# A change to a kernel

A Trainium2 kernel in raw Bass. Each change is traced through the code before it is run; then its result is given, and at the end why.

## The inputs

From the reference program:

~~~python
D_MODEL = 1024
BATCH = 1
SEQ = 1024
DEPTH = 1
HEAD_DIM = 64
RET_HEADS = 8
NSA_Q_HEADS = 8
NSA_KV_HEADS = 2
NSA_GROUP = NSA_Q_HEADS // NSA_KV_HEADS
RET_WIDTH = RET_HEADS * HEAD_DIM
NSA_WIDTH = NSA_Q_HEADS * HEAD_DIM
MIX_WIDTH = RET_WIDTH + NSA_WIDTH
KV_WIDTH = NSA_KV_HEADS * HEAD_DIM
RET_CHUNK = 128
RET_THETA = 10000.0
ROPE_THETA = 500000.0
ROPE_DIM = HEAD_DIM // 4
CMP_BLOCK = 32
CMP_STRIDE = 16
CMP_HIDDEN = 256
SEL_BLOCK = 64
SEL_TOPK = 16
WINDOW = 512
NSA_QBLOCK = 64
N_BRANCH = 3
D_FF = 2816
CONV_WIDTH = 3
PLE_DIM = 256
EPS = 1e-6
IN_SIZES = [RET_WIDTH, RET_WIDTH, RET_WIDTH, RET_WIDTH,
            NSA_WIDTH,
            KV_WIDTH, KV_WIDTH, KV_WIDTH, KV_WIDTH, KV_WIDTH, KV_WIDTH,
            NSA_Q_HEADS * N_BRANCH]
IN_WIDTH = int(sum(IN_SIZES))
IN_SPLITS = [int(v) for v in np.cumsum(IN_SIZES)[:-1]]
kernel_name = 'hymba_retnet_nsa_convffn_ple'
_drawn_inputs = setup_inputs
def setup_inputs(seed: int = 0) -> dict:
    key = jax.random.key(seed)
    ks = jax.random.split(key, 24)
    nrm = lambda k, shape, s: jax.random.normal(k, shape, jnp.float32) * s
    L = DEPTH
    inp = {}
    inp['x'] = nrm(ks[0], (BATCH, SEQ, D_MODEL), 1.0)
    inp['p'] = nrm(ks[1], (DEPTH, BATCH, SEQ, PLE_DIM), 1.0)
    offset = jax.random.randint(ks[2], (BATCH, 1), 0, 4096, dtype=jnp.int32)
    inp['positions'] = offset + jnp.arange(SEQ, dtype=jnp.int32)[None, :]
    inp['norm_mix_w'] = 1.0 + nrm(ks[3], (L, D_MODEL), 0.02)
    inp['w_in'] = nrm(ks[4], (L, D_MODEL, IN_WIDTH), D_MODEL ** -0.5)
    inp['ret_gn_w'] = 1.0 + nrm(ks[5], (L, RET_WIDTH), 0.02)
    inp['cmp_pos'] = nrm(ks[6], (L, CMP_BLOCK, HEAD_DIM), 0.02)
    inp['cmp_k_w1'] = nrm(ks[7], (L, CMP_BLOCK * HEAD_DIM, CMP_HIDDEN), (CMP_BLOCK * HEAD_DIM) ** -0.5)
    inp['cmp_k_w2'] = nrm(ks[8], (L, CMP_HIDDEN, HEAD_DIM), CMP_HIDDEN ** -0.5)
    inp['cmp_v_w1'] = nrm(ks[9], (L, CMP_BLOCK * HEAD_DIM, CMP_HIDDEN), (CMP_BLOCK * HEAD_DIM) ** -0.5)
    inp['cmp_v_w2'] = nrm(ks[10], (L, CMP_HIDDEN, HEAD_DIM), CMP_HIDDEN ** -0.5)
    inp['w_out'] = nrm(ks[11], (L, MIX_WIDTH, D_MODEL), MIX_WIDTH ** -0.5)
    inp['norm_ffn_w'] = 1.0 + nrm(ks[12], (L, D_MODEL), 0.02)
    inp['ffn_w_up'] = nrm(ks[13], (L, D_MODEL, 2 * D_FF), D_MODEL ** -0.5)
    inp['ffn_conv_w'] = nrm(ks[14], (L, CONV_WIDTH, D_FF), CONV_WIDTH ** -0.5)
    inp['ffn_conv_b'] = nrm(ks[15], (L, D_FF), 0.01)
    inp['ffn_w_down'] = nrm(ks[16], (L, D_FF, D_MODEL), D_FF ** -0.5)
    inp['ple_w'] = nrm(ks[17], (L, PLE_DIM, D_MODEL), PLE_DIM ** -0.5)
    inp['ple_gate_w'] = nrm(ks[18], (L, D_MODEL, D_MODEL), D_MODEL ** -0.5)
    inp['final_norm_w'] = 1.0 + nrm(ks[19], (D_MODEL,), 0.02)
    return inp
def setup_inputs(seed=0):
    import zlib
    import numpy as np
    out = dict(_drawn_inputs(seed))
    spreads = {}
    factors = {'norm_mix_w': 3.512,
     'ret_gn_w': 6.956,
     'cmp_pos': 57.99,
     'norm_ffn_w': 11.945,
     'ffn_conv_b': 32.301,
     'final_norm_w': 22.845,
     'p': 8.0,
     'ple_w': 8.0,
     'ple_gate_w': 8.0}
    for name, (base, spread) in spreads.items():
        noise = np.random.default_rng([zlib.crc32(name.encode()), seed]).standard_normal(out[name].shape)
        drawn = base * np.exp(spread * noise) if base else spread * noise
        out[name] = __import__('jax').numpy.asarray(drawn.astype(out[name].dtype))
    for name, factor in factors.items():
        out[name] = (out[name] * factor).astype(out[name].dtype)
    return out
~~~

## The kernel

This version passes the check below. Parts that the changes do not touch are left out, as marked.

~~~python
from contextlib import ExitStack
import numpy as np
import concourse.bass as bass
from concourse import mybir
ALU = mybir.AluOpType
ACT = mybir.ActivationFunctionType
AX_X = mybir.AxisListType.X
F32 = mybir.dt.float32
F32R = mybir.dt.float32r
BF16 = mybir.dt.bfloat16
I32 = mybir.dt.int32
P = 128
S = 1024
D = 1024
NT = S // P
NK = D // P
HD = 64
# ... lines 18 to 20 left out
RG = QH // G
CMP_BLOCK, CMP_STRIDE, CMP_HID = 32, 16, 256
NCMP = (S - CMP_BLOCK) // CMP_STRIDE + 1
CJ = CMP_BLOCK // 2
WIN_T = 4
# ... lines 26 to 30 left out
SCALE = HD ** -0.5
MASKED = -1e30
FLOOR = -1e29
# ... lines 34 to 52 left out
def constants():
# ... lines 54 to 58 left out
    n = np.arange(NCMP)[None, None, :]
    t = np.arange(NT)[None, :, None] * P + np.arange(P)[:, None, None]
    cm = np.zeros((P, NT, HD))
    cm[:, :, :NCMP] = np.where(n * CMP_STRIDE + CMP_BLOCK - 1 <= t, 0.0, MASKED)
# ... lines 63 to 69 left out
    for at, half, theta in ((0, ROPE_R, 10000.0), (ROPE_R, ROPE_N, 500000.0)):
# ... lines 71 to 83 left out
        self.nc, self.at = nc, at
    def put(self, name, shape, dt):
        size = {BF16: 2}.get(dt, 4) * int(np.prod(shape[1:]))
        t = self.nc.alloc_sbuf_tensor_at(name, shape, dt, offset=self.at)
        self.at += (size + 127) // 128 * 128
        return t
def build(nc, xt, x, pt, pos, cst_d, wmix_d, wffn_d, gnw, w_in, cpos, ck_w1, ck_w2, cv_w1, cv_w2,
# ... lines 91 to 94 left out
    with ctx:
# ... lines 96 to 99 left out
        ps = ctx.enter_context(nc.psum_tensor("ps", [P, 8, 512], F32))
# ... lines 101 to 118 left out
        NST = 3
# ... lines 120 to 149 left out
        osq = r.put("osq", [P, RH, HD], F32)
        oout = r.put("oout", [P, RH, HD], F32)
        gst = r.put("gst", [P, 4, RH], F32)
        r = Region(nc, ret_at)
        xraw = r.put("xraw", [P, NK, S], F32)
        xsq = r.put("xsq", [P, 2, CH], F32)
        xacc = r.put("xacc", [P, S], F32)
        assert r.at <= r1.at + 44 * 1024
        r = Region(nc, ret_at)
        posi = nc.alloc_sbuf_tensor_at("posi", [P, NT], I32, offset=r1.at + 44 * 1024)
        ang_r = Region(nc, r1.at + 44 * 1024 + 64)
        posf = ang_r.put("posf", [P, NT], F32)
        ang = ang_r.put("ang", [P, NT, NA], F32)
        turns = ang_r.put("turns", [P, NT, NA], F32)
        red = ang_r.put("red", [P, NT, NA], F32)
        red2 = ang_r.put("red2", [P, NT, NA], F32)
        ones = ang_r.put("ones", [P, 1], F32)
        a = Region(nc, START)
        nsah = a.put("nsah", [P, 4, S], F32R)
        nsal = a.put("nsal", [P, 4, S], F32R)
        reth = a.put("reth", [P, 4, S], F32R)
        retl = a.put("retl", [P, 4, S], F32R)
        OUT_AT = a.at
        aks = a.put("aks", [P, 2, G, S], F32R)
        akx = a.put("akx", [P, 2, G, S], F32R)
        av2 = a.put("av2", [P, 2, NT, G, 2 * HD], F32R)
        cks = a.put("cks", [P, G * NCMP + 2], F32R)
        ckx = a.put("ckx", [P, G * NCMP + 2], F32R)
        cv2 = a.put("cv2", [NCMP, G, 2 * HD], F32R)
        aro = a.put("aro", [P, 2, RH * HD], F32)
        PROB_AT = a.at
        NPR = S + (WIN_T + 1) * P + HD
        prob = a.put("prob", [P, 2, RG, NPR], F32)
        NPT = 2
        pth = a.put("pth", [P, NPT, 512], F32R)
        ptl = a.put("ptl", [P, NPT, 512], F32R)
        NPW = 2
        ptw = a.put("ptw", [P, NPW, 512], F32)
        aqr = a.put("aqr", [P, 2, RG * HD], F32)
        aq2 = a.put("aq2", [P, RG, 2, HD], F32R)
        aqt = a.put("aqt", [P, 2, 512], F32R)
        comb = a.put("comb", [P, 2, 2 * P], F32)
        nb = a.put("nb", [P, 4], F32)
        den = a.put("den", [P, 4, 2], F32)
# ... lines 194 to 199 stand in the diff
        assert q2_at + NT * 4 * P * 4 <= vh_at and ret_at + NT * 2 * P * 4 <= q2_at
        b = Region(nc, q2_at + NT * 4 * P * 4)
        kspl = b.put("kspl", [P, 2, NT, G, 2, HD], F32R)
        b = Region(nc, START)
        cw1 = b.put("cw1", [P, 2, CJ, CMP_HID], F32)
        cb = b.put("cb", [P, 2, CJ, G * NCMP], F32)
        chidT = b.put("chidT", [P, 2, 2, G * NCMP], F32)
        cw2 = b.put("cw2", [P, 2, 2, HD], F32)
        cposb = b.put("cposb", [P, CJ], F32)
        c2 = b.put("c2", [G * NCMP, 2 * HD], F32R)
        o = Region(nc, OUT_AT)
        h = o.put("h", [P, NT, D], F32)
        LATE_AT = o.at
        NOW = NK
        OW_PLACE = (3, 4, 5, 0, 1, 2, 6, 7)
        owh, owl, owraw = [], [], []
        for i in range(NOW):
            o = Region(nc, LATE_AT + OW_PLACE[i] * 8 * CH * 2)
            owh.append(o.put(f"owh{i}", [P, 2, CH], F32R))
            owraw.append(nc.alloc_sbuf_tensor_at(f"owraw{i}", [P, 2, CH], F32, offset=o.at))
            owl.append(o.put(f"owl{i}", [P, 2, CH], F32R))
        OW_END = LATE_AT + NOW * 8 * CH * 2
        assert PROB_AT <= LATE_AT + 3 * 8 * CH * 2 and LATE_AT + 6 * 8 * CH * 2 <= PROB_AT + RG * NPR * 4
        f = Region(nc, START)
        hth = f.put("hth", [P, NK, S], F32R)
        htl = f.put("htl", [P, NK, S], F32R)
        assert f.at == OUT_AT
        f = Region(nc, LATE_AT)
        WU1_AT = f.at
        wuh1 = f.put("wuh1", [P, NK, 2 * P], F32R)
        wul1 = f.put("wul1", [P, NK, 2 * P], F32R)
        WD_AT = f.at
        wdraw = f.put("wdraw", [P, D], F32)
        wdh = f.put("wdh", [P, 2, D], F32R)
        wdl = f.put("wdl", [P, 2, D], F32R)
        taps = f.put("taps", [P, 2, 4], F32)
        GATE_AT = f.at
        gate = f.put("gate", [P, S + 2], F32)
        act_ = f.put("act_", [P, S], F32)
        FFA_AT = f.at
        ffa = f.put("ffa", [P, S], F32)
        ffh = f.put("ffh", [P, 2, S], F32R)
        ffl = f.put("ffl", [P, 2, S], F32R)
        assert f.at >= OW_END
# ... lines 244 to 296 left out
        q2h_done, q2l_done, k2h_done, k2l_done = sem("q2h_done"), sem("q2l_done"), sem("k2h_done"), sem("k2l_done")
# ... lines 298 to 305 left out
        reto_s = sem("reto_s")
        NS = NCH * NT
        DVE_CH, ACT_CH = (0, 1, 4, 5), (2, 3, 6)
        def dve_steps(s):
            return sum(u // NT in DVE_CH for u in range(s))
        def act_steps(s):
            return sum(u // NT in ACT_CH for u in range(s))
        def copy_steps(s):
            return sum(u // NT in (4, 5) for u in range(s))
        def stored(eng, s):
            eng.wait_ge(store_s[s % NST], 16 * (s // NST + 1))
        WIDE = NT
        def proj_bank(s):
            return s % WIDE if s < 2 * NT else s % 2
        def freed_step(s):
            return s - WIDE if s < 2 * NT + 2 else s - 2
        AHEAD = RR
        def slice_at(s, k):
            c, t = divmod(s, NT)
            if c == 0:
                return NK + AHEAD + t if k == 3 and t < NK - AHEAD else None
            if c + 1 < NCH:
                late = RW - NK
                if t < late and k == 3:
                    return NT * (c + 1) + t
                if t == NT - 1 and 2 <= k < 2 + NT - late:
                    return NT * (c + 1) + late + k - 2
            return None
        RET0 = 21 * NK
        RSLOTS = 32
        def ret_slots(s, k, table):
            m = s * NK + k - RET0
            for r in (m // RSLOTS - 1, m // RSLOTS):
                if 0 <= r < NT:
                    for fn, args in table.get(m - RSLOTS * r, ()):
                        fn(r, *args)
        kraw_in, vraw_in, cpos_in, comp_in = sem("kraw_in"), sem("vraw_in"), sem("cpos_in"), sems("comp_in", 2)
        kt_done, cb_done, hid_done, gelu_done = sem("kt_done"), sem("cb_done"), sem("hid_done"), sem("gelu_done")
        ck_done, ckh_done, ckl_done, ckt_done, cks_done, ckx_done = (
            sem("ck_done"), sem("ckh_done"), sem("ckl_done"), sem("ckt_done"), sem("cks_done"), sem("ckx_done"))
        kh_done, kl_done, kk_done, aks_done, akx_done, akx2_done = (
            sem("kh_done"), sem("kl_done"), sem("kk_done"), sem("aks_done"), sem("akx_done"), sem("akx2_done"))
        aqr_in, aro_in = sems("aqr_in", 2), sems("aro_in", 2)
        aqh_done, aql_done = sem("aqh_done"), sem("aql_done")
# ... lines 350 to 355 stand in the diff
        hsq_done, hms_done, hrs_done, hs_done = sem("hsq_done"), sem("hms_done"), sem("hrs_done"), sem("hs_done")
        ht_full, ht_h, ht_l = sem("ht_full"), sem("ht_h"), sem("ht_l")
        wu_in, wd_in, taps_in = sems("wu_in", 2), sem("wd_in"), sems("taps_in", 2)
        wuh_done, wul_done, wdh_done, wdl_done = sem("wuh_done"), sem("wul_done"), sem("wdh_done"), sem("wdl_done")
        up_g, up_v, gate_ev, tap_done, conv_done, silu_done = (
            sem("up_g"), sem("up_v"), sem("gate_ev"), sem("tap_done"), sem("conv_done"), sem("silu_done"))
        ffa_done, ffh_done, ffl_done, dn_done, dn_add = sem("ffa_done"), sem("ffh_done"), sem("ffl_done"), sem("dn_done"), sem("dn_add")
        conv_mid = sem("conv_mid")
        gwh_done, gwl_done = sem("gwh_done"), sem("gwl_done")
        pw_in, pe_in, PART0, gw_in, GW0 = comp_in[0], comp_in[1], 32, xt_in, 48
        gt_full, gt_h, gt_l = sem("gt_full"), sem("gt_h"), sem("gt_l")
        pg_done, sig_done, pmul_done, pg_add = sem("pg_done"), sem("sig_done"), sem("pmul_done"), sem("pg_add")
        fsq_done, FSQ0, fms_done, FMS0 = sq_done, 2 * NK, ms_done, 2
        frs_done, fin_done = sem("frs_done"), sem("fin_done")
        out_s = sems("out_s", 2)
        NV = NT * G
        def key_tiles(v):
            t = v // G
            w0 = max(0, t - WIN_T)
            return ([(0, j, j * P, P) for j in range(t + 1)]
                    + [(1, j, S + (j - w0) * P, P) for j in range(w0, t + 1)]
                    + [(2, 0, S + (WIN_T + 1) * P, NCMP)])
        def plan_attention():
            per = 2 * RG
            slots = [[] for _ in range(per * (NV + 1) + 3)]
            for v in range(NV):
                base = per * (v + 1) + 1
                tail = []
                if v % 2 == 0:
                    tail.append(("turn_ret", v // 2))
                n = len(key_tiles(v))
                for j in range(n + 2):
                    if j < n:
                        tail.append(("turn_p", v, j))
                    if j >= 2:
                        tail.append(("output", v, j - 2))
                for x, st in enumerate(tail):
                    slots[base + per * x // len(tail)].append(st)
                slots[base + per - 1].append(("sum", v))
                slots[base + per].append(("combine", v))
                if v + 1 < NV:
                    slots[per * v].append(("split_q", v + 1))
                    slots[per * v + RG].append(("turn_q", v + 1))
            return slots
# ... lines 400 to 444 left out
        def bc(ap, shape):
            return ap.to_broadcast(shape)
        block = ctx.enter_context(nc.Block())
        @block.sync
        def _(sp):
# ... lines 450 to 526 left out
            def ffn_load(f, u, q, first):
                for i in range(2):
                    if first:
                        sp.wait_ge(exp_done, 2 * RG * NV)
# ... lines 531 to 621 left out
        def _(act):
# ... lines 623 to 650 left out
            def evac(s):
# ... lines 652 to 658 left out
                src, dst, by = ps[:, proj_bank(s), :], stage[:, s % NST, :], rstd[:, t:t + 1]
                if c in (4, 5):
                    nc.scalar.activation(dst, src, ACT.Copy, scale=by).then_inc(copy_ev, 1)
                elif c == 2:
                    nc.scalar.activation(dst, src, ACT.Copy, scale=by).then_inc(act_ev, 1)
                elif c == 3:
                    nc.scalar.activation(dst, src, ACT.Silu, scale=by).then_inc(act_ev, 1)
                else:
                    nc.scalar.activation(dst[:, 0:2 * P], src[:, 0:2 * P], ACT.Copy, scale=by)
                    nc.scalar.activation(gates[:, t].rearrange("p a b -> p (a b)"), src[:, 2 * P:2 * P + 3 * QH],
# ... lines 669 to 671 left out
            def q_high(r):
# ... lines 673 to 675 left out
                nc.scalar.activation(q2[:, :, 0], heads(0), ACT.Copy).then_inc(q2h_done, 1)
            def k_high(r):
# ... lines 678 to 680 left out
                nc.scalar.activation(k2[:, :, 0], heads(1), ACT.Copy).then_inc(k2h_done, 1)
# ... lines 682 to 687 left out
            def kd_high(r):
# ... lines 689 to 693 left out
                nc.scalar.activation(kdh[:], bc(kd[:].rearrange("p a (o d) -> p a o d", o=1), [P, RH, 2, HD]),
# ... lines 695 to 741 left out
                nc.scalar.activation(kspl[:, i, :, :, 0], gd(kraw[:, :, 1 + i]), ACT.Copy).then_inc(kh_done, 1)
            for e in range(8):
                br, g_, q4 = e // 4, e // 2 % 2, e % 2
                act.wait_ge(kk_done, e + 1)
                nc.scalar.activation(aks[:, br, g_, q4 * 512:(q4 + 1) * 512], ps[:, 4 + e % 2, :], ACT.Copy).then_inc(aks_done, 1)
                act.wait_ge(aks_done, e + 1)
                nc.scalar.activation(akx[HD:P, br, g_, q4 * 512:(q4 + 1) * 512],
                                     aks[0:HD, br, g_, q4 * 512:(q4 + 1) * 512].bitcast(F32), ACT.Copy).then_inc(akx_done, 1)
            act.wait_ge(vraw_in, 16)
            for i in range(2):
                nc.scalar.activation(av2[:, i, :, :, 0:HD], gd(vraw[:, :, i]), ACT.Copy).then_inc(kh_done, 1)
            for i in range(2):
                act.wait_ge(hid_done, i + 1)
                nc.scalar.activation(chidT[:, i].rearrange("p b n -> p (b n)"), ps[:, 6 + i, 0:2 * G * NCMP], ACT.Gelu_apprx_tanh) \
                    .then_inc(gelu_done, 1)
            act.wait_ge(ck_done, 1)
            nc.scalar.activation(c2[:, 0:HD], ps[0:G * NCMP, 1, 0:HD], ACT.Copy)
            nc.scalar.activation(cv2[:, :, 0:HD], ps[0:NCMP, 1, P:2 * P].rearrange("p (g d) -> p g d", g=G), ACT.Copy) \
                .then_inc(ckh_done, 1)
            act.wait_ge(cks_done, 1)
            nc.scalar.activation(ckx[HD:P], cks[0:HD].bitcast(F32), ACT.Copy)
            nc.scalar.activation(ckx[0:HD], cks[HD:P].bitcast(F32), ACT.Copy).then_inc(ckx_done, 1)
            def q_split_high(st):
                v = st[1]
                act.wait_ge(aqr_in[v % 2], 16 * (v // 2 + 1))
                if v:
                    act.wait_ge(tr_full, turns_of["turn_q", v - 1] + 1)
                nc.scalar.activation(aq2[:, :, 0], aqr[:, v % 2].rearrange("p (r d) -> p r d", r=RG), ACT.Copy,
                                     scale=SCALE).then_inc(aqh_done, 1)
            def q_turned(st):
                v = st[1]
                act.wait_ge(tr_full, turns_of[st] + 1)
                if v >= 2:
                    act.wait_ge(qk_done, 2 * RG * (v - 1))
                nc.scalar.activation(aqt[:, v % 2], ps[:, turn_bank(st), :], ACT.Copy).then_inc(tr_h, 1)
            def exponentials(v, i):
                n, t = 2 * RG * v + i, v // G
                r_, br = divmod(i, 2)
                act.wait_ge(nb_done, n + 1)
                if v >= 2:
                    act.wait_ge(tr_full, turns_of["turn_p", v - 2, len(key_tiles(v - 2)) - 1] + 1)
                s_, pr = ps[:, 2 * br:2 * br + 2, :].rearrange("p a n -> p (a n)"), prob[:, v % 2, r_]
                m, q = n % 4, n // 2 % 4
                if br == 0:
                    nc.scalar.activation(pr[:, 0:(t + 1) * P], s_[:, 0:(t + 1) * P], ACT.Exp, bias=nb[:, m:m + 1],
# ... lines 787 to 802 stand in the diff
                act.wait_ge(tr_full, turns_of[st] + 1)
                if freed_by[st]:
                    act.wait_ge(pv_done, freed_by[st])
                to = ptw[0:w, at] if whole(st) else pth[0:w, at]
                nc.scalar.activation(to, ps[0:w, turn_bank(st), :], ACT.Copy).then_inc(tr_h, 1)
            def ret_high(st):
                t = st[1]
                act.wait_ge(tr_full, turns_of[st] + 1)
                nc.scalar.activation(reth[:, :, t * P:(t + 1) * P], ps[:, turn_bank(st), :].rearrange("p (k n) -> p k n", k=4),
                                     ACT.Copy).then_inc(tr_h, 1)
            def ow_high(i):
                ow_in(act, i)
                nc.scalar.activation(owh[i][:], owraw[i][:], ACT.Copy).then_inc(owh_done, 1)
            def swap(st):
                v = st[1]
                act.wait_ge(pv_done, outs_of[v, len(key_tiles(v)) - 1] + 1)
                if v:
                    act.wait_ge(csum_done, v)
                o_ = ps[:, 7, :].rearrange("p (a b n) -> p a b n", a=2, b=2)
                c_ = comb[:, 0].rearrange("p (a n) -> p a n", a=2)
                nc.scalar.activation(c_[0:HD], o_[HD:P, :, 0], ACT.Copy)
                nc.scalar.activation(c_[HD:P], o_[0:HD, :, 1], ACT.Copy).then_inc(swap_done, 1)
            def nsa_high(st):
                v = st[1]
                t, g_ = divmod(v, G)
                act.wait_ge(csum_done, v + 1)
                nc.scalar.activation(nsah[:, 2 * g_:2 * g_ + 2, t * P:(t + 1) * P],
                                     comb[:, 1].rearrange("p (a n) -> p a n", a=2), ACT.Copy).then_inc(nsah_done, 1)
            q_split_high(("split_q", 0))
            q_turned(("turn_q", 0))
            for n, slot in enumerate(slots):
                for st in slot:
                    {"split_q": q_split_high, "turn_q": q_turned, "turn_p": p_high, "turn_ret": ret_high,
                     "sum": swap, "combine": nsa_high}.get(st[0], skip)(st)
                if n < 2 * RG * NV:
                    exponentials(*divmod(n, 2 * RG))
                if n in OW_SLOTS:
                    ow_high(OW_SLOTS[n])
            def h_square(t):
                act.wait_ge(op_add, UNITS.index((t, 1)) + 1)
                if t >= 2:
                    act.wait_ge(ht_full, 2 * (t - 2) + 2)
                nc.scalar.activation(hs[:, t % 2], h[:, t], ACT.Square, accum_out=hst[:, 0, t:t + 1]).then_inc(hsq_done, 1)
            def ht_high(t):
# ... lines 847 to 879 left out
            def ffn_act(f, u, q, first, last=False):
# ... lines 881 to 894 left out
                nc.scalar.activation(act_[:], gate[:, 2:S + 2], ACT.Identity, scale=taps[:, u, 2:3],
                                     bias=taps[:, u, 3:4]).then_inc(tap_done, 1)
# ... lines 897 to 923 left out
            def square_out(n):
                t, half = divmod(n, 2)
                act.wait_ge(pg_add, n + 1)
                nc.scalar.activation(sqj[:, n % 2], h[:, t, half * CH:(half + 1) * CH], ACT.Square, scale=1.0 / 32,
                                     accum_out=fst[:, half, t:t + 1]).then_inc(fsq_done, 1)
# ... lines 929 to 946 left out
        def _(pe):
# ... lines 948 to 999 left out
            def scores(r, f, heads):
# ... lines 1001 to 1051 left out
            for f in range(2):
                for at, fn in ((4, turn_q), (5, turn_k)):
                    table[13 * f + at].append((fn, (f,)))
                for at, fn in ((9, scores), (11, cross)):
# ... lines 1056 to 1092 left out
                if e >= 2:
                    pe.wait_ge(aks_done, e - 1)
                for i in range(4):
                    mm = transpose_r(ps[:, 4 + e % 2, i * P:(i + 1) * P],
                                     kspl[:, br, 4 * q4 + i, g_].rearrange("p a d -> p (a d)"))
                mm.then_inc(kk_done, 1)
            for i in range(2):
                pe.wait_ge(comp_in[i], 32)
                pe.wait_ge(cb_done, i + 1)
                for half in range(2):
                    for j in range(CJ):
                        mm = nc.tensor.matmul(ps[:, 6 + i, half * G * NCMP:(half + 1) * G * NCMP],
                                              cw1[:, i, j, half * P:(half + 1) * P], cb[:, i, j],
                                              start=(j == 0), stop=(j == CJ - 1))
                mm.then_inc(hid_done, 1)
            pe.wait_ge(gelu_done, 2)
            for j in range(2):
                nc.tensor.matmul(ps[0:G * NCMP, 1, 0:HD], chidT[:, 0, j], cw2[:, 0, j], start=(j == 0), stop=(j == 1))
            for g_ in range(G):
                for j in range(2):
                    mm = nc.tensor.matmul(ps[0:NCMP, 1, P + g_ * HD:P + (g_ + 1) * HD],
                                          chidT[:, 1, j, g_ * NCMP:(g_ + 1) * NCMP], cw2[:, 1, j], start=(j == 0), stop=(j == 1))
            mm.then_inc(ck_done, 1)
            pe.wait_ge(ckl_done, 1)
            nc.tensor.transpose(ps[:, 2, 0:G * NCMP].bitcast(F32R), c2[:], ident_r[0:G * NCMP, 0:G * NCMP]).then_inc(ckt_done, 1)
            pe.wait_ge(ckx_done, 1)
            pe.wait_ge(akx_done, 8)
            pe.wait_ge(akx2_done, 8)
            pe.wait_ge(kl_done, 4)
            def turn_free(st):
                n = turns_of[st] - NTR
                if n >= 0:
                    if turn_list[n][0] == "turn_q" or whole(turn_list[n]):
                        pe.wait_ge(tr_h, n + 1)
                    else:
                        pe.wait_ge(tr_l, low_of(n + 1))
            def q_turn(st):
                pe.wait_ge(aql_done, st[1] + 1)
                turn_free(st)
                for i in range(RG):
                    mm = transpose_r(ps[:, turn_bank(st), i * P:(i + 1) * P], aq2[:, i].rearrange("p a d -> p (a d)"))
                mm.then_inc(tr_full, 1)
            def qk(v, i):
                n, (t, g_), (r_, br) = 2 * RG * v + i, divmod(v, G), divmod(i, 2)
# ... lines 1137 to 1142 stand in the diff
                for c in range(0, width, 512):
                    w = min(512, width - c)
                    bank = 2 * br + c // 512
                    at = w0 * P + c
                    nc.tensor.matmul(ps[:, bank, 0:w], q_, aks[:, br, g_, at:at + w], start=True, stop=False)
                    masks = []
                    if br and t >= WIN_T and c == 0:
                        masks.append((0, far_b))
                    if c + w == width:
                        masks.append((w - P, diag_b))
                    mm = nc.tensor.matmul(ps[:, bank, 0:w], q_, akx[:, br, g_, at:at + w], start=False, stop=not masks)
                    for m, (off, mask) in enumerate(masks):
                        mm = nc.tensor.matmul(ps[:, bank, off:off + P], ident_b[:], mask, start=False, stop=(m == len(masks) - 1))
                if i == 1:
                    for head in range(RG):
                        qc = aqt[:, v % 2, head * P:(head + 1) * P]
                        sc_ = ps[:, 3, P + head * HD:P + (head + 1) * HD]
                        nc.tensor.matmul(sc_, qc, cks[:, g_ * NCMP:g_ * NCMP + HD], start=True, stop=False)
                        nc.tensor.matmul(sc_, qc, ckx[:, g_ * NCMP:g_ * NCMP + HD], start=False, stop=False)
                        mm = nc.tensor.matmul(sc_, ident_b[:], cmp_b[:, t], start=False, stop=True)
                mm.then_inc(qk_done, 1)
            def p_turn(st):
                v, j = st[1:]
                br, _, at, w = key_tiles(v)[j]
                pe.wait_ge(norm_done, 2 * RG * (v + 1) - (br == 0))
                turn_free(st)
                for r_ in range(RG):
                    mm = transpose_f(ps[0:w, turn_bank(st), r_ * P:(r_ + 1) * P], prob[:, v % 2, r_, at:at + w])
                mm.then_inc(tr_full, 1)
            def pv(st):
                v, j = st[1:]
                tiles = key_tiles(v)
                br, kt, _, w = tiles[j]
                turn, g_ = ("turn_p", v, j), v % G
                at = place_of[turn]
                if whole(turn):
                    pe.wait_ge(tr_h, turns_of[turn] + 1)
                else:
                    pe.wait_ge(tr_l, low_of(turns_of[turn] + 1))
                if j == 0 and v:
                    pe.wait_ge(csum_done, v)
                vals = cv2[:, g_] if br == 2 else av2[:, br, kt, g_]
                out_ = ps[:, 7, :]
                first, last = j == 0, j == len(tiles) - 1
# ... lines 1187 to 1228 left out
            pe.wait_ge(exp_done, 2 * RG * NV)
# ... lines 1230 to 1365 left out
        def _(dve):
            count = [0]
            def chain(ins):
                count[0] += 1
                ins.then_inc(dve_chain, 1)
                dve.wait_ge(dve_chain, count[0])
            def mark(ins):
                count[0] += 1
                ins.then_inc(dve_chain, 1)
                return count[0]
            chain(nc.vector.memset(ones[:], 1.0))
# ... lines 1377 to 1387 left out
            def add_squares(half, k):
# ... lines 1389 to 1393 left out
                else:
                    dve.wait_ge(acc_done, e)
                    nc.vector.tensor_tensor(xacc[:, tok], xacc[:, tok], xsq[:, e % 2], ALU.add).then_inc(acc_done, 1)
            def mean_square(half):
                tt = slice(half * NT // 2, (half + 1) * NT // 2)
                dve.wait_ge(ss_done, half + 1)
                nc.vector.tensor_scalar(ms[:, tt], ps[:, 6 + half, 0:NT // 2], 1.0 / D, EPS, ALU.mult, ALU.add).then_inc(ms_done, 1)
# ... lines 1401 to 1413 left out
            chain(nc.vector.tensor_copy(posf[:], posi[:]))
            chain(nc.vector.tensor_tensor(ang[:], bc(posf[:].rearrange("p (t o) -> p t o", o=1), [P, NT, NA]),
                                          bc(cst[:, C_INV:C_INV + NA].rearrange("p (o a) -> p o a", o=1), [P, NT, NA]),
                                          ALU.mult))
            chain(nc.vector.tensor_scalar(turns[:], ang[:], 1.0 / (2 * np.pi), MAGIC, ALU.mult, ALU.add))
            chain(nc.vector.tensor_scalar(turns[:], turns[:], -MAGIC, None, ALU.add))
            for part in two_pi_parts():
                chain(nc.vector.scalar_tensor_tensor(ang[:], turns[:], -part, ang[:], ALU.mult, ALU.add))
# ... lines 1422 to 1424 left out
            chain(nc.vector.scalar_tensor_tensor(red2[:], red[:], -1.0, red[:], ALU.mult, ALU.max))
            nc.vector.tensor_scalar(red2[:], red2[:], -1.0, np.pi / 2, ALU.mult, ALU.add).then_inc(red_done, 1)
            dve.wait_ge(rstd_done, 2)
            dve.wait_ge(sin_done, 2)
            for i in range(2):
                chain(nc.vector.tensor_tensor(tab[:, i], tab[:, i], bc(rstd[:].rearrange("p (t o) -> p t o", o=1), [P, NT, NA]),
                                              ALU.mult))
            chain(nc.vector.tensor_scalar(tab[:, 2:4], tab[:, 0:2], SCALE, None, ALU.mult))
            def rope(s, src, dst, heads, half, cs):
# ... lines 1434 to 1436 left out
                wide = lambda t: bc(t.rearrange("p (o a) -> p o a", o=1), shape)
                A = ropa[:, 0:n].rearrange("p (a b c) -> p a b c", b=2, c=half)
                B = ropb[:, 0:n].rearrange("p (a b c) -> p a b c", b=2, c=half)
                x1, x2 = src[:, :, 0:half], src[:, :, half:2 * half]
# ... lines 1441 to 1446 left out
                nc.vector.tensor_tensor(dst[:, :, half:2 * half], A[:, :, 1], B[:, :, 1], ALU.add).then_inc(dve_st, 1)
            def evac(s):
# ... lines 1449 to 1456 left out
                src, dst = ps[:, proj_bank(s), :], stage[:, s % NST, :]
                if c < 2:
                    v = lambda ap: ap.rearrange("p (a d) -> p a d", d=HD)
                    rope(s, v(src), v(dst), RH, ROPE_R, (tab[:, 2 * c, t, 0:ROPE_R], tab[:, 2 * c + 1, t, 0:ROPE_R]))
                else:
# ... lines 1462 to 1464 left out
                    rope(s, v(src), v(dst), n, ROPE_N, (tab[:, 0, t, ROPE_R:NA], tab[:, 1, t, ROPE_R:NA]))
            def heads(i):
                return rin[:, i].rearrange("p (a d) -> p a d", a=RH)
            def per_head(at, n=HD):
                return bc(cst[:, at:at + RH].rearrange("p (a o) -> p a o", o=1), [P, RH, n])
            def q_low(r):
                dve.wait_ge(q2h_done, r + 1)
                nc.vector.tensor_tensor(q2[:, :, 1], heads(0), q2[:, :, 0].bitcast(F32), ALU.subtract).then_inc(q2l_done, 1)
            def k_low(r):
                dve.wait_ge(k2h_done, r + 1)
# ... lines 1475 to 1483 left out
            def kd_low(r):
# ... lines 1485 to 1487 left out
                nc.vector.tensor_tensor(kdl[:], bc(kd[:].rearrange("p a (o d) -> p a o d", o=1), [P, RH, 2, HD]),
# ... lines 1489 to 1506 left out
            def state(r):
# ... lines 1508 to 1513 left out
                else:
                    dve.wait_ge(sl_done, r)
                    chain(nc.vector.tensor_tensor(stt[:], stf[:], per_head(C_CD), ALU.mult))
                    nc.vector.tensor_tensor(stf[:], stt[:], kv, ALU.add).then_inc(st_done, 1)
# ... lines 1518 to 1522 left out
            def o_read(r):
                dve.wait_ge(in_done, 2 * r + 2)
                intra = ps[:, 7, :].rearrange("p (a d) -> p a d", a=RH)
                if r:
                    dve.wait_ge(oout_done, r)
                    dve.wait_ge(cr_done, 2 * r)
                    chain(nc.vector.tensor_tensor(osq[:], ps[:, 6, :].rearrange("p (a d) -> p a d", a=RH),
                                                  per_head(C_QD), ALU.mult))
                    nc.vector.tensor_tensor(oc[:], osq[:], intra, ALU.add).then_inc(oread, 1)
                else:
                    nc.vector.tensor_copy(oc[:], intra).then_inc(oread, 1)
            def o_center(r):
                dve.wait_ge(oread, r + 1)
                chain(nc.vector.reduce_sum(gst[:, 0], oc[:], AX_X))
                chain(nc.vector.tensor_scalar(gst[:, 1], gst[:, 0], 1.0 / HD, None, ALU.mult))
                nc.vector.tensor_tensor(oc[:], oc[:], bc(gst[:, 1].rearrange("p (a o) -> p a o", o=1), [P, RH, HD]),
                                        ALU.subtract).then_inc(osub_done, 1)
            def o_var(r):
                dve.wait_ge(osq_done, r + 1)
                chain(nc.vector.reduce_sum(gst[:, 0], osq[:], AX_X))
                nc.vector.tensor_scalar(gst[:, 2], gst[:, 0], 1.0 / HD, EPS, ALU.mult, ALU.add).then_inc(var_done, 1)
            def o_out(r):
# ... lines 1545 to 1548 left out
                chain(nc.vector.tensor_tensor(oc[:], oc[:], bc(gst[:, 3].rearrange("p (a o) -> p a o", o=1), [P, RH, HD]),
                                              ALU.mult))
                chain(nc.vector.tensor_tensor(oc[:], oc[:], gnb[:].rearrange("p (a d) -> p a d", a=RH), ALU.mult))
# ... lines 1552 to 1574 left out
            dve.wait_ge(cpos_in, 16)
            for i in range(2):
                dve.wait_ge(kt_done, i + 1)
                for g_ in range(G):
                    src = ps[g_ * HD:(g_ + 1) * HD, 2 * i:2 * i + 2, :].rearrange("p a (m b c) -> p (a m) b c", b=8, c=2)
                    for par in range(2):
                        for q in range(2):
                            half = slice(par * HD, (par + 1) * HD)
                            ins = nc.vector.tensor_tensor(
                                cb[half, i, q * 8:(q + 1) * 8, g_ * NCMP:(g_ + 1) * NCMP],
                                src[:, q:q + NCMP, :, par].rearrange("p m b -> p b m"),
                                bc(cposb[half, q * 8:(q + 1) * 8].rearrange("p (b o) -> p b o", o=1), [HD, 8, NCMP]), ALU.add)
                ins.then_inc(cb_done, 1)
            for e in range(8):
                br, g_, q4 = e // 4, e // 2 % 2, e % 2
                dve.wait_ge(aks_done, e + 1)
                nc.vector.tensor_copy(akx[0:HD, br, g_, q4 * 512:(q4 + 1) * 512],
                                      aks[HD:P, br, g_, q4 * 512:(q4 + 1) * 512].bitcast(F32)).then_inc(akx2_done, 1)
            for i in range(2):
                dve.wait_ge(kh_done, 3 + i)
                low(av2[:, i, :, :, HD:], gd(vraw[:, :, i]), av2[:, i, :, :, 0:HD]).then_inc(kl_done, 1)
            dve.wait_ge(ckh_done, 1)
            low(c2[:, HD:], ps[0:G * NCMP, 1, 0:HD], c2[:, 0:HD])
            low(cv2[:, :, HD:], ps[0:NCMP, 1, P:2 * P].rearrange("p (g d) -> p g d", g=G), cv2[:, :, 0:HD]).then_inc(ckl_done, 1)
            dve.wait_ge(ckt_done, 1)
            nc.vector.memset(cks[:, G * NCMP:].bitcast(F32), 0.0)
            nc.vector.tensor_copy(cks[:, 0:G * NCMP], ps[:, 2, 0:G * NCMP]).then_inc(cks_done, 1)
            def q_split_low(st):
                v = st[1]
                dve.wait_ge(aqh_done, v + 1)
                nc.vector.scalar_tensor_tensor(aq2[:, :, 1], aqr[:, v % 2].rearrange("p (r d) -> p r d", r=RG), SCALE,
                                               aq2[:, :, 0].bitcast(F32), ALU.mult, ALU.subtract).then_inc(aql_done, 1)
            def row_max(v, i):
                n, t, br = 2 * RG * v + i, v // G, i % 2
                dve.wait_ge(qk_done, n + 1)
                m = n % 4
                s_ = ps[:, 2 * br:2 * br + 2, :].rearrange("p a n -> p (a n)")
                if br == 0:
                    nc.vector.reduce_max(nb[:, m:m + 1], s_[:, 0:(t + 1) * P], AX_X, negate=True).then_inc(nb_done, 1)
                    return
                w = (t - max(0, t - WIN_T) + 1) * P
                if i > 1:
                    nc.vector.reduce_max(nb[:, m:m + 1], s_[:, 0:w], AX_X, negate=True).then_inc(nb_done, 1)
                    return
# ... lines 1619 to 1627 stand in the diff
                return mark(nc.vector.reciprocal(rd[:, n % 4], den[:, n % 4]))
            def cmp_tiles(v):
                at = S + (WIN_T + 1) * P
# ... lines 1631 to 1636 stand in the diff
                dve.wait_ge(dve_chain, guarded)
                return mark(nc.vector.reciprocal(c_[:, C_RD], c_[:, C_DEN]))
            def cmp_scale(v, inverted):
                c_, (t, g_) = cmpst[:, v % 2], divmod(v, G)
                dve.wait_ge(dve_chain, inverted)
                return mark(nc.vector.tensor_tensor(c_[:, C_BY], c_[:, C_RD], gates[:, t, g_ * RG:(g_ + 1) * RG, 0], ALU.mult))
            def cmp_normalize(v, scaled):
                dve.wait_ge(dve_chain, scaled)
                by = bc(cmpst[:, v % 2, C_BY].rearrange("p (r o) -> p r o", o=1), [P, RG, NCMP])
                nc.vector.tensor_tensor(cmp_tiles(v), cmp_tiles(v), by, ALU.mult)
            def normalize_sel(v, r_, inverted):
                n, (t, g_) = RG * v + r_, divmod(v, G)
                hd = g_ * RG + r_
                dve.wait_ge(dve_chain, inverted)
                p_ = prob[:, v % 2, r_, 0:(t + 1) * P]
                nc.vector.tensor_scalar(p_, p_, rd[:, n % 4, 0:1], gates[:, t, hd, 1:2], ALU.mult, ALU.mult).then_inc(norm_done, 1)
            def normalize_win(v, r_):
                n, (t, g_) = RG * v + r_, divmod(v, G)
                hd = g_ * RG + r_
                p_ = prob[:, v % 2, r_, S:S + (t - max(0, t - WIN_T) + 1) * P]
                nc.vector.tensor_scalar(p_, p_, rd[:, n % 4, 1:2], gates[:, t, hd, 2:3], ALU.mult, ALU.mult).then_inc(norm_done, 1)
            def p_low(st):
                at = place_of[st]
                w = key_tiles(st[1])[st[2]][3]
                dve.wait_ge(tr_h, turns_of[st] + 1)
                low(ptl[0:w, at], ps[0:w, turn_bank(st), :], pth[0:w, at]).then_inc(tr_l, 1)
            def ret_low(st):
                t = st[1]
                dve.wait_ge(tr_h, turns_of[st] + 1)
                tok = slice(t * P, (t + 1) * P)
                low(retl[:, :, tok], ps[:, turn_bank(st), :].rearrange("p (k n) -> p k n", k=4), reth[:, :, tok]).then_inc(tr_l, 1)
            def add_parts(st):
                v = st[1]
                dve.wait_ge(swap_done, v + 1)
                if v:
                    dve.wait_ge(nsal_done, v)
                o_ = ps[:, 7, :].rearrange("p (a b n) -> p a b n", a=2, b=2)
                c_ = comb[:].rearrange("p c (a n) -> p c a n", a=2)
                nc.vector.tensor_tensor(c_[0:HD, 1], o_[0:HD, :, 0], c_[0:HD, 0], ALU.add)
                nc.vector.tensor_tensor(c_[HD:P, 1], o_[HD:P, :, 1], c_[HD:P, 0], ALU.add).then_inc(csum_done, 1)
            def nsa_low(st):
                v = st[1]
                t, g_ = divmod(v, G)
                c_ = comb[:].rearrange("p c (a n) -> p c a n", a=2)
                dve.wait_ge(nsah_done, v + 1)
                tok = slice(t * P, (t + 1) * P)
                low(nsal[:, 2 * g_:2 * g_ + 2, tok], c_[:, 1], nsah[:, 2 * g_:2 * g_ + 2, tok]).then_inc(nsal_done, 1)
# ... lines 1684 to 1687 left out
            for n, slot in enumerate(slots):
# ... lines 1689 to 1693 left out
                if n % 2 == 0 and due:
                    v_, head = divmod(behind, RG)
                    inverted = invert_sum(v_, head)
                    if head == 0:
# ... lines 1698 to 1700 left out
                if n % 2 == 0 and due:
                    normalize_sel(v_, head, inverted)
                    if head == 1:
                        cmp_normalize(v_, scaled)
                if n % 2 == 1 and due:
                    if head == 0:
                        turned = cmp_invert(v_, guarded)
                    normalize_win(v_, head)
                    if head == 0:
# ... lines 1710 to 1714 left out
            def stream_ms(t):
                dve.wait_ge(hsq_done, t + 1)
                nc.vector.tensor_scalar(hst[:, 1, t:t + 1], hst[:, 0, t:t + 1], 1.0 / D, EPS, ALU.mult, ALU.add).then_inc(hms_done, 1)
# ... lines 1718 to 1720 left out
            def out_add(n):
# ... lines 1722 to 1724 left out
                nc.vector.tensor_tensor(hh, hh, ps[:, unit_bank(n), :], ALU.add).then_inc(op_add, 1)
# ... lines 1726 to 1752 left out
            def down_add(f, o_):
# ... lines 1754 to 1756 left out
                nc.vector.tensor_tensor(hh, hh, ps[:, 4 + o_ % 4, :], ALU.add).then_inc(dn_add, 1)
# ... lines 1758 to 1764 left out
            def ffn_dve(f, u, q, first, last=False):
# ... lines 1766 to 1770 left out
                nc.vector.scalar_tensor_tensor(act_[:], gate[:, 1:S + 1], taps[:, u, 1:2], act_[:], ALU.mult, ALU.add).then_inc(conv_mid, 1)
                dve.wait_ge(conv_mid, f + 1)
                nc.vector.scalar_tensor_tensor(act_[:], gate[:, 0:S], taps[:, u, 0:1], act_[:], ALU.mult, ALU.add).then_inc(conv_done, 1)
# ... lines 1774 to 1785 left out
            chain(nc.vector.memset(gate[:, 0:2], 0.0))
# ... lines 1787 to 1803 left out
            def final_ms(t):
                dve.wait_ge(fsq_done, FSQ0 + 2 * t + 2)
                nc.vector.tensor_scalar(fst[:, 2, t:t + 1], fst[:, 0, t:t + 1], fst[:, 1, t:t + 1], EPS, ALU.add, ALU.add) \
# ... lines 1807 to 1820 left out
            for n in range(OPS):
# ... lines 1822 to 1830 left out
                nc.vector.tensor_tensor(hh, hh, pmul[:, n % 2], ALU.add).then_inc(pg_add, 1)
# ... lines 1832 to 1867 left out
~~~

## The check

Each version is built for the chip and then run in the instruction-level simulator with its race detector on. The run must end, and the outputs must be finite and agree with the reference within bounds. A version can fail by a data race, a semaphore race, a deadlock, NaN or inf, wrong values, a read of memory that it has not written, or a refusal by the build. The simulator fills memory that was never written with NaN and refuses most reads of bytes that still belong to an earlier tile.

## Change 1, to the kernel above

~~~diff
--- before.py
+++ after.py
@@ -194,6 +194,7 @@
         rd = a.put("rd", [P, 4, 2], F32)
         cmpst = a.put("cmpst", [P, 2, 5, RG], F32)
         C_MAX, C_BIAS, C_DEN, C_RD, C_BY = range(5)
+        csub = a.put("csub", [P, RG, HD], F32)
         assert a.at <= 229344, a.at
         kraw = nc.alloc_sbuf_tensor_at("kraw", [P, NT, 4, P], F32, offset=q2_at)
         vraw = nc.alloc_sbuf_tensor_at("vraw", [P, NT, 2, P], F32, offset=ret_at)
@@ -350,6 +351,7 @@
         tr_full, tr_h, tr_l = sem("tr_full"), sem("tr_h"), sem("tr_l")
         qk_done, nb_done, exp_done, norm_done, pv_done = (
             sem("qk_done"), sem("nb_done"), sem("exp_done"), sem("norm_done"), sem("pv_done"))
+        csub_done, CSUB0, cexp_done, CEXP0 = q2h_done, NT, k2h_done, NT
         swap_done, csum_done, nsah_done, nsal_done = sem("swap_done"), sem("csum_done"), sem("nsah_done"), sem("nsal_done")
         h_in, wfb_in = sem("h_in"), sem("wfb_in")
         owh_done, owl_done, ow_used, op_done, op_add = sem("owh_done"), sem("owl_done"), sem("ow_used"), sem("op_done"), sem("op_add")
@@ -787,16 +789,15 @@
                                          accum_out=den[:, q, 0:1]).then_inc(exp_done, 1)
                 else:
                     w = (t - max(0, t - WIN_T) + 1) * P
+                    if i == 1 and t >= WIN_T:
+                        act.wait_ge(csub_done, CSUB0 + v + 1)
                     ins = nc.scalar.activation(pr[:, S:S + w], s_[:, 0:w], ACT.Exp, bias=nb[:, m:m + 1],
                                                accum_out=den[:, q, 1:2])
+                    ins.then_inc(exp_done, 1)
                     if i == 1:
+                        act.wait_ge(csub_done, CSUB0 + v + 1)
                         at = S + (WIN_T + 1) * P
-                        for head in range(RG):
-                            src = s_[:, 5 * P + head * HD:5 * P + head * HD + NCMP]
-                            ins = nc.scalar.activation(prob[:, v % 2, head, at:at + NCMP], src, ACT.Exp,
-                                                       bias=cmpst[:, v % 2, C_BIAS, head:head + 1],
-                                                       accum_out=cmpst[:, v % 2, C_DEN, head:head + 1])
-                    ins.then_inc(exp_done, 1)
+                        nc.scalar.activation(prob[:, v % 2, :, at:at + NCMP], csub[:, :, 0:NCMP], ACT.Exp).then_inc(cexp_done, 1)
             def p_high(st):
                 at = place_of[st]
                 w = key_tiles(st[1])[st[2]][3]
@@ -1137,6 +1138,8 @@
                 pe.wait_ge(tr_h, turns_of["turn_q", v] + 1)
                 if n >= 2:
                     pe.wait_ge(exp_done, n - 1)
+                if i == 3:
+                    pe.wait_ge(csub_done, CSUB0 + v + 1)
                 q_ = aqt[:, v % 2, r_ * P:(r_ + 1) * P]
                 w0 = 0 if br == 0 else max(0, t - WIN_T)
                 width = (t + 1 - w0) * P
@@ -1619,9 +1622,13 @@
                 c_ = cmpst[:, v % 2]
                 scores = s_[:, 5 * P:5 * P + RG * HD].rearrange("p (r n) -> p r n", r=RG)[:, :, 0:NCMP]
                 maximum = mark(nc.vector.reduce_max(c_[:, C_MAX], scores, AX_X, negate=True))
-                nc.vector.reduce_max(nb[:, m:m + 1], s_[:, 0:w], AX_X, negate=True)
+                nc.vector.reduce_max(nb[:, m:m + 1], s_[:, 0:w], AX_X, negate=True).then_inc(nb_done, 1)
                 dve.wait_ge(dve_chain, maximum)
-                nc.vector.tensor_scalar(c_[:, C_BIAS], c_[:, C_MAX], -FLOOR * SCALE, None, ALU.min).then_inc(nb_done, 1)
+                chain(nc.vector.tensor_scalar(c_[:, C_BIAS], c_[:, C_MAX], -FLOOR * SCALE, None, ALU.min))
+                if v:
+                    dve.wait_ge(cexp_done, CEXP0 + v)
+                nc.vector.tensor_tensor(csub[:, :, 0:NCMP], scores, bc(c_[:, C_BIAS].rearrange("p (r o) -> p r o", o=1), [P, RG, NCMP]),
+                                        ALU.add).then_inc(csub_done, 1)
             def invert_sum(v, r_):
                 n = RG * v + r_
                 dve.wait_ge(exp_done, 2 * n + 2)
@@ -1631,6 +1638,8 @@
                 return prob[:, v % 2, :, at:at + NCMP]
             def cmp_guard(v):
                 c_ = cmpst[:, v % 2]
+                dve.wait_ge(cexp_done, CEXP0 + v + 1)
+                chain(nc.vector.reduce_sum(c_[:, C_DEN], cmp_tiles(v), AX_X))
                 return mark(nc.vector.tensor_scalar(c_[:, C_DEN], c_[:, C_DEN], 1e-30, None, ALU.max))
             def cmp_invert(v, guarded):
                 c_ = cmpst[:, v % 2]
~~~

### Trace

1. The hunks in order.
 - Allocation: `csub` [P, RG, HD] F32 is appended to region `a`, 4·64·4 = 1024 bytes.
 - Semaphores: `csub_done` is `q2h_done` with base NT = 8, and `cexp_done` is `k2h_done` with base 8.
 - ACT `exponentials`: `exp_done` now comes from the window Exp. Four biased per-head Exps become one Exp of `csub`, incrementing `cexp_done`. A `csub_done` wait comes before the window Exp for t >= 4, and before the new Exp always.
 - PE `qk`: a `csub_done` wait at i == 3.
 - DVE `row_max`: `nb_done` moves to the window maximum, and `csub` is computed from bank 3.
 - DVE `cmp_guard`: a `cexp_done` wait and a `reduce_sum` into C_DEN.

2. Space. From OUT_AT, aks, akx and av2 take 16384 each, cks and ckx 512 each, cv2 1024 and aro 4096, so PROB_AT is OUT_AT + 55296. prob has NPR = 1728 and takes 55296. pth, ptl and ptw take 12288, aqr 2048, aq2 2048, aqt 4096, comb 2048, nb, den and rd 384, and cmpst 256 after padding. `csub` therefore lies at OUT_AT + 133760 and ends at +134784. OUT_AT is START + 65536, so the end is START + 200320, and the assert needs START <= 29024. START's lines are left out, so the total cannot be closed; the growth is 1 KiB.

3. Does a later buffer overlay `csub`? With CH = 512, the value that fits the eight `ow` places and their assert, OW_END is OUT_AT + 98304, below +133760. The printed `f` buffers end at about OUT_AT + 98560. Buffers in lines 244 to 296 cannot be judged. Earlier-phase tiles at those bytes would have to be finished before `row_max(0,1)`, which waits for `qk_done`. PE reaches that only after `akx_done`, `akx2_done`, `kl_done` and `ckx_done`. No printed tile conflicts.

4. Reused semaphores. `q_high(r)` on ACT raises `q2h_done` once per r, to 8. `q_low(r)` on DVE waits r + 1, so DVE has seen 8 before it issues any `csub` increment. The first such increment makes 9, and ACT and PE wait for 8 + v + 1. Retention waits of at most 8 cannot be met by the new increments, since those begin only after 8 has been seen. `k2h_done` is raised by ACT both times: `k_high` to 8, then `cexp` for v = 0 to 9. `k_low` on DVE waits for up to 8. The count agrees at both ends: v = 15 gives 24 on each.

5. DVE `row_max(v,1)`, v = 0. It waits `qk_done` 2. `maximum` reads bank 3 columns 128 on (5·128 = 640 in `s_`). The window maximum raises `nb_done` to 2. `dve.wait_ge(dve_chain, maximum)` guards C_MAX, and `chain` makes DVE wait for C_BIAS before `csub` reads it. The Vector page warns that a same-engine read after write needs a semaphore; both reads have one. `csub` takes one PSUM tensor and one SBUF broadcast, so the limit of one PSUM input holds. For v = 1 it first waits `cexp_done` 9, which says that `cexp(0)` has read the single `csub` buffer. For v = 15 it waits 23, from `cexp(14)`.

6. Does ACT share a PSUM bank with DVE now that `nb_done` is early? The Trainium skill (PSUM page) makes any two engines on one bank and quadrant an error, reads included. At t = 0 the window is w = 128, at t = 3 it is 512; both lie in bank 2, while `csub` reads bank 3. At t = 4, w = 640 reaches bank 3, and there `if i == 1 and t >= WIN_T: act.wait_ge(csub_done, CSUB0 + v + 1)` holds ACT back. The window maximum over bank 2 is itself the instruction that raises `nb_done`, so it has finished. This closes for every t.

7. PE overwriting bank 3. The next writer of bank 2 after (v,1), and from t = 4 on of bank 3 too, is (v,3). The old wait `exp_done` n − 1 proves that the window Exp is finished. The added `csub_done` wait proves the DVE read of the scores is finished. (v,2) uses banks 0 and 1. (v+1,1) follows (v,3) in PE order. So the block removed from ACT leaves no unguarded PSUM reader.

8. Deadlock? DVE needs `cexp(v-1)`, which ACT issues in `exponentials(v-1,1)`. That needs `csub(v-1)`, already issued earlier on DVE. For t >= 4 ACT waits on `csub(v)` before the window Exp; `csub(v)` needs nothing from that Exp. PE at (v,3) waits on `csub(v)`, which needs only `qk(v,1)` and `cexp(v-1)`. Its old `exp_done` wait already required `row_max(v,1)` to have been reached. `cmp_guard(v)` waits `cexp(v)`. At the same head 0, `invert_sum` already waits `exp_done` 2n + 2, the window Exp of (v,1), and ACT issues `cexp` right behind it with `csub(v)` its only wait. `row_max(v,1)` has been issued by then, since that Exp needed its `nb_done`. No cycle appears, and the unseen slot code does not alter this argument.

9. Other users of the moved `exp_done`. `invert_sum` reads `den`, written by the selected and window Exps that raise it. The compressed denominator used to ride on the same count; `cmp_guard` now has its own `cexp_done` wait, then `chain(reduce_sum)`, then the clamp. Later, `cmp_invert` waits `guarded`, `cmp_scale` waits `inverted`, and `cmp_normalize` waits `scaled`, all after that wait. The final `exp_done` thresholds of 2·RG·NV fall after (15,7), long after `cexp(15)` on ACT, whose queue is strict FIFO by the PSUM page; DVE has also waited on it in `cmp_guard(15)`.

10. Writes to prob's compressed columns. `cexp(v)` writes buffer v % 2 after the wait on `tr_full` for the last key tile of v − 2, the compressed one, which stands at the top of `exponentials`. PE's transpose of those columns waits `norm_done` 8(v+1), or one less for a selected tile, so it follows the DVE normalization at head 0/1. C_DEN of v − 2 has been read on DVE before `reduce_sum` writes it.

11. Values and operands. Before: exp(score + C_BIAS) with an accumulator. Now score + C_BIAS is formed in fp32 on DVE and exponentiated with no bias, and the 63 values are summed on DVE. C_BIAS is the negated maximum capped at 1.25e28. A fully masked row gives about −1e30 + 1.25e28, so Exp returns 0, the sum is 0, and the clamp to 1e-30 keeps the reciprocal finite. A row with allowed keys has sum at least about 1. `csub` column 63 is never written, and `csub[:, :, 0:NCMP]` never reads it. Both ACT operands are [128, 4, 63], and `reduce_sum` over X gives [128, 4], the shape of `c_[:, C_DEN]`. No NaN and no uninitialised read follow.

12. Forecast. No certain fault was met. The riskiest new access is DVE's read of bank 3 for `csub` beside ACT's window Exp and PE's next scores. It is closed by the `t >= WIN_T` wait on ACT and the `i == 3` wait on PE. What remains open is the unseen START against the assert, and unseen overlays or aliases. The version is expected to pass.

Verdict before the run: it passes the check (chance of passing: 84 in 100).

### Result

The version passed the check. It also gave the right result on a Trainium2 chip.

## Why change 1 passed

A near version failed with a data race:

~~~text
PsumBankConflict: PSUM bank conflict (core 0): Activation READ(ps) and the earlier DVE READ(ps) both use PSUM bank 3, partitions 0-31, and nothing orders them: the earlier instruction is DVE instruction #800 and engine Activation is only synchronized with DVE instructions through #798.
Prior Instruction I-11960 : DVE TensorTensor wait:S[k2h_done]>=16 out=[dt.float32@csub_122_set:[[256, 128], [64, 4], [1, 63]]] in=[dt.float32@ps_set+1664:[[4096, 128], [64, 4], [1, 63]], dt.float32@cmpst_121_set+4:[[40, 128], [1, 4], [0, 63]]] op=AluOpType.add  update:S[q2h_done]++1
[cut]
~~~

From that version to this one:

~~~diff
--- before.py
+++ after.py
@@ -790,4 +790,6 @@
                 else:
                     w = (t - max(0, t - WIN_T) + 1) * P
+                    if i == 1 and t >= WIN_T:
+                        act.wait_ge(csub_done, CSUB0 + v + 1)
                     ins = nc.scalar.activation(pr[:, S:S + w], s_[:, 0:w], ACT.Exp, bias=nb[:, m:m + 1],
                                                accum_out=den[:, q, 1:2])
~~~

The early `nb_done` is where this could most easily have broken. The window `reduce_max` now raises it, while the `csub` subtraction, two DVE instructions later, still reads `scores` in PSUM bank 3 (column 5·128 = 640 of `s_`, column 128 of that bank). `w` is at most 512 while t < WIN_T, so the window Exp reads bank 2 only. At t = 4, `w` is 640 and the Exp enters bank 3.

`if i == 1 and t >= WIN_T: act.wait_ge(csub_done, CSUB0 + v + 1)` keeps ACT behind that read. The near version lacks just those two lines. Its message names the pair: Activation READ(ps) against DVE TensorTensor I-11960, bank 3. Its `wait:S[k2h_done]>=16` is CEXP0 + 8, so v = 8 and t = 4, the first 640-wide window; `ps_set+1664` is 3·512 + 128. ACT was synchronized with DVE only through #798 (likely the window maximum), and #800 is the subtraction.

The rule is in the message and on the PSUM skill page: two engines on one bank and quadrant, reads against reads included, need an order. On the PE side, `pe.wait_ge(csub_done, CSUB0 + v + 1)` at i == 3 keeps PE off the bank.

The trace in hindsight. The forecast was right. Step 6 decided it: it found w = 640 at t = 4 and quoted the ACT wait, the exact line the near version lacks. Steps 4 and 5 agree with the message: `k2h_done` reaches 16 before `csub` at v = 8. The byte sums of steps 2 and 3 recount to 133760 and 98560. Step 2 could not close the limit because START is left out; the build's acceptance settles it. Steps 3 and 8 leaned on unseen overlays and slot code, and step 9 on the unprinted call of `cmp_guard`; the simulator pass settles these for the checker, and the right result on the chip agrees.

To carry over. When a completion count is moved to an earlier instruction on one engine, check every later PSUM read of that engine, by bank and at the widest slice: here a 640-column window spills into the bank that DVE is still reading.
